# A change to a kernel

A Trainium2 kernel in Tile for eight cores. Each change is traced through the code before it is run; then its result is given, and at the end why.

## The reference

~~~python
import jax, jax.numpy as jnp
from jax import lax
import numpy as np
D_MODEL = 2048
BATCH = 1
SEQ = 256
DEPTH = 1
N_HEADS = 16
HEAD_DIM = 128
ATTN_WIDTH = N_HEADS * HEAD_DIM
MOBA_BLOCK = 256
MOBA_TOPK = 3
Q_CHUNK = 64
CONV_WIDTH = 1024
CONV_KERNEL = 31
D_FF = 5632
LN_EPS = 1e-5
DN_ALPHA = (2 * DEPTH) ** 0.25
DN_BETA = (8 * DEPTH) ** -0.25
IN_SPLITS = [ATTN_WIDTH, ATTN_WIDTH, ATTN_WIDTH, 2 * CONV_WIDTH, D_MODEL, D_MODEL]
IN_COLS = sum(IN_SPLITS)
kernel_name = "moba_conformer_gated_hybrid_deepnorm"
def alibi_slopes():
    return jnp.asarray(np.array([2.0 ** (-8.0 * (h + 1) / N_HEADS) for h in range(N_HEADS)], dtype=np.float32))
def layer_norm(x, g, b):
    xf = x.astype(jnp.float32)
    mu = jnp.mean(xf, -1, keepdims=True)
    var = jnp.mean(jnp.square(xf - mu), -1, keepdims=True)
    return ((xf - mu) * lax.rsqrt(var + LN_EPS)).astype(x.dtype) * g + b
def swiglu(x, wg, wu, wd):
    return (jax.nn.silu(x @ wg) * (x @ wu)) @ wd
def moba_attention(q, k, v):
    B, H, S, Dh = q.shape
    L = MOBA_BLOCK
    nb = -(-S // L)
    pad = ((0, 0), (0, 0), (0, nb * L - S), (0, 0))
    kp = jnp.pad(k, pad)
    vp = jnp.pad(v, pad)
    k_blk = kp.reshape(B, H, nb, L, Dh)
    v_blk = vp.reshape(B, H, nb, L, Dh)
    k_mean = jnp.mean(k_blk.astype(jnp.float32), axis=3)
    q_blk = jnp.arange(S) // L
    gate = jnp.einsum('bhsd,bhnd->bhsn', q.astype(jnp.float32), k_mean)
    past = jnp.arange(nb)[None, :] < q_blk[:, None]
    gate = jnp.where(past, gate, -jnp.inf)
    n_sel = min(MOBA_TOPK, nb)
    _, sel_idx = lax.top_k(gate, n_sel)
    sel_valid = jnp.arange(n_sel)[None, :] < q_blk[:, None]
    scale = HEAD_DIM ** -0.5
    slopes = alibi_slopes()
    sl4 = slopes.reshape(1, H, 1, 1)
    sl5 = slopes.reshape(1, H, 1, 1, 1)
    bi = jnp.arange(B)[:, None, None, None]
    hi = jnp.arange(H)[None, :, None, None]
    def chunk(c):
        t0 = c * Q_CHUNK
        t = t0 + jnp.arange(Q_CHUNK)
        q_c = lax.dynamic_slice_in_dim(q, t0, Q_CHUNK, axis=2)
        idx_c = lax.dynamic_slice_in_dim(sel_idx, t0, Q_CHUNK, axis=2)
        val_c = lax.dynamic_slice_in_dim(sel_valid, t0, Q_CHUNK, axis=0)
        k_sel = k_blk[bi, hi, idx_c]
        v_sel = v_blk[bi, hi, idx_c]
        s_sel = idx_c[..., None] * L + jnp.arange(L)
        sc_sel = jnp.einsum('bhqd,bhqnld->bhqnl', q_c, k_sel).astype(jnp.float32) * scale
        sc_sel = sc_sel - sl5 * (t[:, None, None] - s_sel).astype(jnp.float32)
        sc_sel = jnp.where(val_c[:, :, None], sc_sel, -jnp.inf)
        own0 = (t0 // L) * L
        k_own = lax.dynamic_slice_in_dim(kp, own0, L, axis=2)
        v_own = lax.dynamic_slice_in_dim(vp, own0, L, axis=2)
        s_own = own0 + jnp.arange(L)
        sc_own = jnp.einsum('bhqd,bhld->bhql', q_c, k_own).astype(jnp.float32) * scale
        sc_own = sc_own - sl4 * (t[:, None] - s_own[None, :]).astype(jnp.float32)
        sc_own = jnp.where(s_own[None, :] <= t[:, None], sc_own, -jnp.inf)
        scores = jnp.concatenate([sc_sel.reshape(B, H, Q_CHUNK, n_sel * L), sc_own], axis=-1)
        p = jax.nn.softmax(scores, axis=-1)
        p_sel = p[..., :n_sel * L].reshape(B, H, Q_CHUNK, n_sel, L).astype(v.dtype)
        p_own = p[..., n_sel * L:].astype(v.dtype)
        return (jnp.einsum('bhqnl,bhqnld->bhqd', p_sel, v_sel)
                + jnp.einsum('bhql,bhld->bhqd', p_own, v_own))
    outs = lax.map(chunk, jnp.arange(S // Q_CHUNK))
    return outs.transpose(1, 2, 0, 3, 4).reshape(B, H, S, Dh)
def conformer_conv(u, w_dw, b_dw, ln_g, ln_b, w_pw2):
    a, g = jnp.split(u, 2, axis=-1)
    h = a * jax.nn.sigmoid(g)
    h = lax.conv_general_dilated(h, w_dw, window_strides=(1,), padding=[(CONV_KERNEL - 1, 0)],
                                 dimension_numbers=('NWC', 'WIO', 'NWC'),
                                 feature_group_count=CONV_WIDTH) + b_dw
    h = jax.nn.silu(layer_norm(h, ln_g, ln_b))
    return h @ w_pw2
def token_mixer(h, w_in, conv_dw, conv_db, conv_ln_g, conv_ln_b, w_conv_out, w_attn_out, w_out):
    B, S, _ = h.shape
    z = h @ w_in
    q, k, v, u, ga, gc = jnp.split(z, list(np.cumsum(IN_SPLITS)[:-1]), axis=-1)
    to_heads = lambda t: t.reshape(B, S, N_HEADS, HEAD_DIM).transpose(0, 2, 1, 3)
    o = moba_attention(to_heads(q), to_heads(k), to_heads(v))
    y_attn = o.transpose(0, 2, 1, 3).reshape(B, S, ATTN_WIDTH) @ w_attn_out
    y_conv = conformer_conv(u, conv_dw, conv_db, conv_ln_g, conv_ln_b, w_conv_out)
    merged = jax.nn.sigmoid(ga) * y_attn + jax.nn.sigmoid(gc) * y_conv
    return merged @ w_out
def setup_float32(seed: int = 0) -> dict:
    key = jax.random.key(0)
    ks = jax.random.split(key, 24)
    f32 = jnp.float32
    nrm = lambda k, shape, s: jax.random.normal(k, shape, f32) * s
    gain = lambda k, n: 1.0 + nrm(k, (DEPTH, n), 0.02)
    bias = lambda k, n: nrm(k, (DEPTH, n), 0.02)
    return {
        "x": jax.random.normal(ks[0], (BATCH, SEQ, D_MODEL), f32),
        "ln1_g": gain(ks[1], D_MODEL), "ln1_b": bias(ks[2], D_MODEL),
        "ffn1_wg": nrm(ks[3], (DEPTH, D_MODEL, D_FF), D_MODEL ** -0.5),
        "ffn1_wu": nrm(ks[4], (DEPTH, D_MODEL, D_FF), D_MODEL ** -0.5),
        "ffn1_wd": nrm(ks[5], (DEPTH, D_FF, D_MODEL), DN_BETA * D_FF ** -0.5),
        "w_in": nrm(ks[6], (DEPTH, D_MODEL, IN_COLS), D_MODEL ** -0.5),
        "conv_dw": nrm(ks[7], (DEPTH, CONV_KERNEL, 1, CONV_WIDTH), CONV_KERNEL ** -0.5),
        "conv_db": bias(ks[8], CONV_WIDTH),
        "conv_ln_g": gain(ks[9], CONV_WIDTH), "conv_ln_b": bias(ks[10], CONV_WIDTH),
        "w_conv_out": nrm(ks[11], (DEPTH, CONV_WIDTH, D_MODEL), DN_BETA * CONV_WIDTH ** -0.5),
        "w_attn_out": nrm(ks[12], (DEPTH, ATTN_WIDTH, D_MODEL), DN_BETA * ATTN_WIDTH ** -0.5),
        "w_out": nrm(ks[13], (DEPTH, D_MODEL, D_MODEL), DN_BETA * D_MODEL ** -0.5),
        "ln2_g": gain(ks[14], D_MODEL), "ln2_b": bias(ks[15], D_MODEL),
        "ffn2_wg": nrm(ks[16], (DEPTH, D_MODEL, D_FF), D_MODEL ** -0.5),
        "ffn2_wu": nrm(ks[17], (DEPTH, D_MODEL, D_FF), D_MODEL ** -0.5),
        "ffn2_wd": nrm(ks[18], (DEPTH, D_FF, D_MODEL), DN_BETA * D_FF ** -0.5),
        "ln3_g": gain(ks[19], D_MODEL), "ln3_b": bias(ks[20], D_MODEL),
    }
def reference_float32(x, ln1_g, ln1_b, ffn1_wg, ffn1_wu, ffn1_wd, w_in, conv_dw, conv_db, conv_ln_g, conv_ln_b,
              w_conv_out, w_attn_out, w_out, ln2_g, ln2_b, ffn2_wg, ffn2_wu, ffn2_wd, ln3_g, ln3_b):
    h = x
    for l in range(DEPTH):
        h = layer_norm(DN_ALPHA * h + 0.5 * swiglu(h, ffn1_wg[l], ffn1_wu[l], ffn1_wd[l]), ln1_g[l], ln1_b[l])
        mix = token_mixer(h, w_in[l], conv_dw[l], conv_db[l], conv_ln_g[l], conv_ln_b[l],
                          w_conv_out[l], w_attn_out[l], w_out[l])
        h = layer_norm(DN_ALPHA * h + mix, ln2_g[l], ln2_b[l])
        h = layer_norm(DN_ALPHA * h + 0.5 * swiglu(h, ffn2_wg[l], ffn2_wu[l], ffn2_wd[l]), ln3_g[l], ln3_b[l])
    return h
_drawn_inputs = setup_float32
def setup_float32(seed=0):
    import zlib
    import numpy as np
    out = dict(_drawn_inputs(seed))
    spreads = {}
    factors = {'ln1_g': 2.681,
     'ln1_b': 2.69,
     'conv_db': 8.0,
     'conv_ln_g': 160.699,
     'conv_ln_b': 168.867,
     'ln2_g': 2.757,
     'ln2_b': 2.718,
     'ln3_g': 24.644,
     'ln3_b': 24.365}
    for name, (base, spread) in spreads.items():
        noise = np.random.default_rng([zlib.crc32(name.encode()), seed]).standard_normal(out[name].shape)
        drawn = base * np.exp(spread * noise) if base else spread * noise
        out[name] = __import__('jax').numpy.asarray(drawn.astype(out[name].dtype))
    for name, factor in factors.items():
        out[name] = (out[name] * factor).astype(out[name].dtype)
    return out
def setup_inputs():
    return {k: jnp.asarray(v).astype(jnp.bfloat16) for k, v in setup_float32(0).items()}
def reference(**inputs):
    out = reference_float32(**{k: v.astype(jnp.float32) for k, v in inputs.items()})
    return jax.tree.map(lambda v: v.astype(jnp.bfloat16), out)
~~~

## The kernel

This version passes the check below. Parts that the changes do not touch are left out, as marked.

~~~python
import numpy as np
import concourse.bass as bass
from concourse import mybir
BF = mybir.dt.bfloat16
F32 = mybir.dt.float32
I32 = mybir.dt.int32
ACT = mybir.ActivationFunctionType
OP = mybir.AluOpType
ALPHA = 2.0 ** 0.25
EPS = 1e-5
SCALE = 128.0 ** -0.5
NEG = -1e30
IN_FLIGHT = 1500000, 1100000
ET = mybir.EngineType
EIGHT = ("core_a", "core_b", "hbm")
def input_shard_spec():
    col3 = (None, None, EIGHT)
    row3 = (None, EIGHT, None)
    col2 = (None, EIGHT)
    return {
        "ffn1_wg": col3, "ffn1_wu": col3, "ffn1_wd": row3,
        "ffn2_wg": col3, "ffn2_wu": col3, "ffn2_wd": row3,
# ... lines 23 to 25 left out
    }
def play(steps, inserts=()):
    inserts = sorted(inserts, key=lambda t: t[0])
    n = 0
    for i, step in enumerate(steps):
        while n < len(inserts) and inserts[n][0] <= i:
            inserts[n][1]()
            n += 1
        step()
    for _, fn in inserts[n:]:
        fn()
class Kernel:
# ... lines 38 to 41 left out
    def sb(self, shape, dt, name, tag=None, bufs=None):
        kw = {}
        if tag:
            kw["tag"] = tag
        if bufs:
            kw["bufs"] = bufs
        return self.pool.tile(shape, dt, name=name, **kw)
    def bank(self, shape, dt=F32):
        self.count += 1
        return self.psum.tile(shape, dt, name=f"ps{self.count}", tag="bank", bufs=8)
    def mm(self, out, lhsT, rhs, start, stop, shared=True):
        self.nc.tensor.matmul(out, lhsT=lhsT, rhs=rhs, start=start, stop=stop, skip_group_check=shared)
    def load(self, out, in_, after=None):
        inst = self.nc.sync.dma_start(out=out, in_=in_)
        size = 2 * int(np.prod(out.shape))
        waits = [after] if after is not None else []
        total = size
        for old, n in reversed(self.loads):
            total += n
            if total > IN_FLIGHT[self.calm]:
                waits.append(old)
                break
        for w in waits:
            self.tc.add_manual_dep(inst.ins, w.name,
                                   mybir.DependencyInfo(mybir.DependencyClass.Sync, mybir.DependencyReason.DATA),
                                   reason="weight loads are paced")
        self.loads.append((inst.ins, size))
    def setup(self):
        nc, ins = self.nc, self.ins
        self.loads, self.calm = [], 0
        self.oxt = [self.sb([128, 2048], BF, f"ox{h}") for h in range(2)]
        self.ox = [t[:].rearrange("p (r m t) -> p r m t", m=2, t=128) for t in self.oxt]
        self.xin = self.sb([128, 16, 2, 128], BF, "xin", tag="w_q")
        self.load_first(0, 2)
        self.load_x(2, 4)
        nc.scalar.preload_act_table_set("exp_and_others")
        idf = self.sb([128, 128], F32, "idf")
        self.ident = self.sb([128, 128], BF, "ident")
        nc.gpsimd.memset(idf[:], 0.0)
        nc.gpsimd.affine_select(out=idf[:], in_=idf[:], compare_op=OP.not_equal, fill=1.0, base=0,
                                pattern=[[-1, 128]], channel_multiplier=1)
        self.idf = idf
        self.ones = self.sb([128, 128], BF, "ones")
        nc.vector.memset(self.ones[:], 1.0)
        self.srow = []
        for h in range(2):
            t = self.sb([128, 256], F32, f"srow{h}")
            nc.vector.memset(t[:], 0.0)
            self.srow.append(t)
        nc.vector.tensor_copy(self.ident[:], idf[:])
        self.load_small()
        self.avg = {}
        for d in (2048, 1024):
            self.avg[d] = self.sb([128, 128], F32, f"avg{d}")
            nc.gpsimd.memset(self.avg[d][:], 1.0 / d)
        self.taps = self.sb([128, 4, 8], F32, "taps")
        nc.gpsimd.memset(self.taps[:], 0.0)
        self.hs = self.sb([128, 4, 288], BF, "hs")
        nc.gpsimd.memset(self.hs[:], 0.0)
        s = self.sb
        self.rv = [s([128, 8, 256], BF, f"rv{h}") for h in range(2)]
        self.hx = [s([128, 8, 16, 16], BF, f"hx{h}") for h in range(2)]
        self.cx = [s([128, 8, 128], BF, f"cx{h}") for h in range(2)]
        self.shared = self.rv + self.hx + self.oxt + self.cx + self.srow
    def load_x(self, lo, hi):
        n = hi - lo
        view = self.xin[:].rearrange("p k h d -> p (k h d)")[:, lo * 256:hi * 256]
        self.nc.sync.dma_start(out=view.rearrange("p (h d) -> p h d", h=2),
                               in_=self.ins["x"][0].rearrange("(h p) d -> p h d", p=128)[:, :, lo * 128:hi * 128])
        self.xn.update({k: (view.rearrange("p (h d) -> p h d", h=2), k - lo) for k in range(lo, hi)})
    def load_first(self, lo, hi):
        if lo == 0:
            self.ga, self.ua, self.xn = [], [], {}
            self.load_x(0, 2)
        i, k = lo // 4, lo % 4
        if k == 0:
            self.ga.append(self.sb([128, 4, 768], BF, f"g1a{i}", tag=f"ga{i}"))
            self.ua.append(self.sb([128, 4, 384], BF, f"u1a{i}", tag=f"ua{i}"))
        ks = slice(k, k + hi - lo)
        self.load(self.ga[i][:, ks, 0:448], self.gu_src(1, "wg")[:, lo:hi, 0:448])
        self.load(self.ua[i][:, ks], self.gu_src(1, "wu")[:, lo:hi, 0:384])
    def load_small(self):
        nc, ins = self.nc, self.ins
        rows = self.sb([98, 128], BF, "rows")
        at = 0
        self.vec = {}
        for n, k in (("conv_dw", 31), ("ln1_g", 16), ("ln1_b", 16), ("ln2_g", 16), ("ln2_b", 16),
                     ("conv_db", 1), ("conv_ln_g", 1), ("conv_ln_b", 1)):
            src = ins[n][0, :, 0, :] if n == "conv_dw" else ins[n][0].rearrange("(k p) -> k p", p=128)
            nc.gpsimd.dma_start(out=rows[at:at + k, :], in_=src)
            self.vec[n] = at
            at += k
        self.rows = rows
        self.rows3 = self.sb([8, 2, 256], BF, "rows3")
        for i, n in enumerate(("ln3_g", "ln3_b")):
            nc.gpsimd.dma_start(out=self.rows3[:, i, :], in_=ins[n][0].rearrange("(c j) -> c j", j=256))
        slopes = np.array([[2.0 ** (-8.0 * (2 * r + h + 1) / 16) for h in range(2)] for r in range(8)], np.float32)
        tab = nc.inline_tensor(slopes, name="alibi_slopes")
        self.slope = self.sb([128, 2], F32, "slope")
        pid = nc.gpsimd.partition_id()
        nc.gpsimd.dma_start(out=self.slope[:], in_=tab[bass.ds(pid, 1), :].to_broadcast([128, 2]))
    def gu_src(self, which, n):
        return self.ins[f"ffn{which}_" + n][0].rearrange("(k p) n -> p k n", p=128)
    def load_gu_a(self, which, pieces, after=None):
        if 0 in pieces:
            self.ga, self.ua = [], []
        for i in pieces:
            self.ga.append(self.sb([128, 4, 768], BF, f"g{which}a{i}", tag=f"ga{i}"))
            self.ua.append(self.sb([128, 4, 384], BF, f"u{which}a{i}", tag=f"ua{i}"))
            for k in (0, 2):
                ks = slice(4 * i + k, 4 * i + k + 2)
                self.load(self.ga[i][:, k:k + 2, 0:448], self.gu_src(which, "wg")[:, ks, 0:448],
                          after if k == 0 else None)
                self.load(self.ua[i][:, k:k + 2], self.gu_src(which, "wu")[:, ks, 0:384])
    def load_gu_b(self, which, after=None):
        for i in range(4):
            self.load(self.ga[i][:, :, 448:768], self.gu_src(which, "wu")[:, 4 * i:4 * i + 4, 384:704],
                      after if i == 0 else None)
    def load_gu_c(self, which, after=None):
        self.gb = self.sb([128, 16, 256], BF, f"g{which}b", tag="gb")
        for j in range(4):
            ks = slice(4 * j, 4 * j + 4)
            self.load(self.gb[:, ks], self.gu_src(which, "wg")[:, ks, 448:704], after if j == 0 else None)
    def load_wd(self, which, after=None):
        src = self.ins[f"ffn{which}_wd"][0]
        self.wd = []
        self.wd5 = self.sb([128, 1024], BF, f"wd{which}_5", tag="wd5")
        for c in range(2):
            self.load(self.wd5[64 * c:64 * c + 64], src[384:448, 1024 * c:1024 * c + 1024], after if c == 0 else None)
        for i, lo in enumerate((0, 128, 256, 448, 576)):
            t = self.sb([128, 2048], BF, f"wd{which}_{i}", tag=f"wd{i}")
            for c in range(2):
                cols = slice(1024 * c, 1024 * c + 1024)
                self.load(t[:, cols], src[lo:lo + 128, cols])
            self.wd.append(t)
    def load_mixer(self, names):
        w = self.ins["w_in"][0].rearrange("(k p) n -> p k n", p=128)
        base = {"q": (0, 256), "k": (2048, 256), "v": (4096, 256), "a": (6144, 128), "g": (7168, 128),
                "ga": (8192, 256), "gc": (10240, 256)}
        for item in names:
            name, after = item if isinstance(item, tuple) else (item, None)
            n, j = name[:-1], int(name[-1])
            lo, cols = base[n]
            off = bass.ds(self.pid_sp * cols + lo, cols)
            if n not in self.w:
                if n in ("ga", "gc"):
                    self.w[n] = [self.sb([128, 8, cols], BF, f"w_{n}{i}", tag=f"wd{i + (2 if n == 'gc' else 0)}")[:]
                                 for i in range(2)]
                else:
                    t = self.sb([128, 16, cols], BF, f"w_{n}", tag=f"w_{n}")
                    self.w[n] = [t[:, 0:8], t[:, 8:16]]
# ... lines 193 to 195 left out
    def load_outs(self):
        for n, key, k, tag in (("ao", "w_attn_out", 16, "o0"), ("co", "w_conv_out", 8, "wd4")):
            t = self.sb([128, k, 256], BF, f"w_{n}", tag=tag)
            src = self.ins[key][0].rearrange("(k p) n -> p k n", p=128)
            for j in range(k // 4):
                self.load(t[:, 4 * j:4 * j + 4], src[:, 4 * j:4 * j + 4])
            self.w[n] = t
        self.wo = []
        src = self.ins["w_out"][0]
        wo = self.sb([128, 2, 2048], BF, "w_wo", tag="o2")
        for m in range(2):
            for c in range(2):
                cols = slice(1024 * c, 1024 * c + 1024)
                self.load(wo[:, m, cols], src[m * 128:(m + 1) * 128, cols])
            self.wo.append(wo[:, m])
    def warm(self, n):
        ps = self.bank([128, 128])
        for _ in range(n):
            self.mm(ps[:], self.ones[:], self.ones[:], True, True)
    def constants(self):
        nc, ins = self.nc, self.ins
        ps = self.bank([128, 128], BF)
# ... lines 218 to 244 left out
        for u in range(2):
            nc.vector.tensor_copy(self.place[:, u, 16 * u:16 * u + 16], self.sel[:])
    def ln3_vectors(self):
        nc = self.nc
        spread = self.sb([8, 8, 16], BF, "spread")
        nc.vector.tensor_copy(spread[:], self.ident[0:8, 0:8].unsqueeze(2).to_broadcast([8, 8, 16]))
        ps = self.bank([128, 2, 256])
        self.mm(ps[:].rearrange("p a j -> p (a j)"), spread[:].rearrange("q c t -> q (c t)"),
                self.rows3[:].rearrange("q a j -> q (a j)"), True, True)
        self.ln3 = self.sb([128, 2, 256], BF, "ln3")
        nc.scalar.copy(self.ln3[:], ps[:])
        self.lng3, self.lnb3 = self.ln3[:, 0, :], self.ln3[:, 1, :]
# ... lines 257 to 271 left out
    def c(self, name, k=1):
        at = self.vec[name]
        return self.col[:, at:at + k]
    def bcast(self, dst, src, pattern, **sizes):
        sem = self.sems.pop()
        inc = self.cc.remote_dma_broadcast_einops(dst, src, remote_sem=sem, repeat=pattern, sizes=sizes or None)
        self.cc.wait_inc(sem, inc, acquire=[dst])
    def rstd(self, key, ps, n, fill=lambda: None, between=()):
        nc = self.nc
        v, y, a = (self.sb([128, n], F32, f"v{i}_{key}", tag=f"v{i}_{n}", bufs=2)[:] for i in range(3))
        nc.scalar.activation(a, ps[:, 0:n], ACT.Square)
        fill()
        other = iter(between)
        step = lambda: next(other, lambda: None)()
        nc.vector.scalar_tensor_tensor(out=v, in0=ps[:, n:2 * n], scalar=EPS, in1=a, op0=OP.add, op1=OP.subtract)
        step()
        nc.vector.tensor_scalar(out=v, in0=v, scalar1=EPS, scalar2=None, op0=OP.max)
        step()
        nc.vector.tensor_scalar(out=y.bitcast(I32), in0=v.bitcast(I32), scalar1=-0.5, scalar2=1597463007.0,
                                op0=OP.mult, op1=OP.add)
        for _ in range(2):
            step()
            nc.vector.scalar_tensor_tensor(out=a, in0=y, scalar=-0.5, in1=y, op0=OP.mult, op1=OP.mult)
            step()
            nc.vector.tensor_tensor(out=a, in0=a, in1=v, op=OP.mult)
            step()
            nc.vector.scalar_tensor_tensor(out=y, in0=a, scalar=1.5, in1=y, op0=OP.add, op1=OP.mult)
        for fn in other:
            fn()
        return y
    def conv_stats(self, h, zz):
        nc = self.nc
        st = self.bank([128, 256])
        self.mm(st[:], self.ones[:], zz[:].rearrange("p a t -> p (a t)"), True, True)
        row = self.sb([1, 256], F32, f"row{h}", tag="row")
        nc.scalar.copy(row[:], st[0:1, :])
        self.bcast(self.srow[h][0:8, :], row[:], "R p f -> S (R p) f")
    def out_banks(self):
        return [(lo, n, self.bank([128, n, 128])) for lo, n in ((0, 4), (4, 4), (8, 4), (12, 2), (14, 2))]
    def rs_send(self, key, h, banks, natural=False):
        nc = self.nc
        src = self.sb([128, 2048], BF, f"rs_{key}{h}", tag="rs")
        sem = self.sems.pop()
        inc = 0
        sent = 0
        for b, (lo, n, ps) in enumerate(banks):
            if natural:
                out, in_ = src[:, lo * 128:(lo + n) * 128], ps[:].rearrange("p n t -> p (n t)")
            else:
                out = src[:].rearrange("p (r k t) -> p k r t", k=16, t=16)[:, lo:lo + n]
                in_ = ps[:].rearrange("p k (r t) -> p k r t", t=16)
            last = (nc.scalar.copy if b % 2 == 0 else nc.vector.tensor_copy)(out, in_)
            if natural and b in (1, 2, 4):
                done = lo + n
                inc += self.cc.remote_dma_broadcast_einops(
                    self.rv[h][:, sent // 2:done // 2].rearrange("p x j -> p (x j)"),
                    src[:, sent * 128:done * 128], remote_sem=sem,
                    rearrange="R (S t) n -> S (R t) n", sizes=dict(t=16))
                sent = done
        if not natural:
            inc = self.cc.remote_dma_broadcast_einops(self.rv[h][:], src[:].rearrange("p (r f) -> p r f", r=8),
                                                      remote_sem=sem, rearrange="R (x f) S n -> S (R f) x n",
                                                      sizes=dict(f=16))
        self.cc.wait_inc(sem, inc, acquire=[self.rv[h][:]])
        return last.ins
    def rs_sum(self, h, ps=None):
        onto = ps is not None
        if not onto:
            ps = self.bank([128, 256])
        for u in range(2):
            for b in range(4):
                self.mm(ps[32 * b:32 * b + 32, :], self.place[:, u, :], self.rv[h][:, 2 * b + u, :],
                        u == 0 and not onto, u == 1)
        return ps
    def ln_begin(self, key, h, resid, scale):
        nc = self.nc
        tot = self.rs_sum(h)
        z = self.sb([128, 256], F32, f"z_{key}{h}", tag="z", bufs=2)
        sq = self.sb([128, 256], F32, f"sq_{key}{h}", tag="sq")
        st = self.sb([128, 2, 16], F32, f"st_{key}{h}", tag="st", bufs=2)
        nc.vector.scalar_tensor_tensor(out=z[:], in0=tot[:], scalar=scale, in1=resid, op0=OP.mult, op1=OP.add)
        nc.scalar.activation(sq[:], z[:], ACT.Square)
        for n, t in enumerate((z, sq)):
            nc.vector.tensor_reduce(out=st[:, n, :], in_=t[:].rearrange("p (k t) -> p t k", t=16),
                                    axis=mybir.AxisListType.X, op=OP.add)
        return z, st
    def ln_end(self, key, h, z, st, parts=1, after_center=lambda: None, between=()):
        nc = self.nc
        ps = self.bank([128, 32])
        self.mm(ps[:], self.avg[2048][:], st[:].rearrange("p a t -> p (a t)"), True, True)
        z3 = z[:].rearrange("p (k t) -> p k t", t=16)
        ln = "ln1" if key == "n1" else "ln2"
        mu = self.sb([128, 16], F32, f"mu_{key}{h}", tag="mu16", bufs=2)
        def over_k(ap, n=16):
            return ap.unsqueeze(1).to_broadcast([128, n, 16])
        def over_t(name, lo=0, n=16):
            return self.c(name, 16)[:, lo:lo + n].unsqueeze(2).to_broadcast([128, n, 16])
        def center():
            nc.scalar.copy(mu[:], ps[:, 0:16])
            nc.gpsimd.tensor_tensor(out=z3, in0=z3, in1=over_k(mu[:]), op=OP.subtract)
            nc.gpsimd.tensor_tensor(out=z3, in0=z3, in1=over_t(ln + "_g"), op=OP.mult)
            after_center()
        rstd = self.rstd(f"{key}{h}", ps, 16, center, between=between)
        own = self.sb([128, 256], BF, f"own_{key}{h}")
        own3 = own[:].rearrange("p (k t) -> p k t", t=16)
        n = 16 // parts
        spans = [slice(lo, lo + n) for lo in range(0, 16, n)]
        for at in spans:
            nc.vector.tensor_tensor(out=z3[:, at], in0=z3[:, at], in1=over_k(rstd, n), op=OP.mult)
        for at in spans:
            self.ln_last = nc.vector.tensor_tensor(out=own3[:, at], in0=z3[:, at], in1=over_t(ln + "_b", at.start, n),
                                                   op=OP.add).ins
            self.bcast(self.hx[h][:, :, at, :].rearrange("p r k t -> p r (k t)"), own[:, at.start * 16:at.stop * 16],
                       "R p f -> S p R f")
        return own
    def gu_weights(self, s, i, k):
        j, k4 = k // 4, k % 4
        if i == 5:
            return self.ga[j][:, k4, 384:512]
        if i < 3:
            return (self.ua if s else self.ga)[j][:, k4, i * 128:(i + 1) * 128]
        if s:
            return self.ga[j][:, k4, 512 + (i - 3) * 128:512 + (i - 2) * 128]
        return self.gb[:, k, (i - 3) * 128:(i - 2) * 128]
    def gu_steps(self, i, rhs, ps):
        return [lambda s=s, k=k: self.mm(ps[:, s, :], self.gu_weights(s, i, k), rhs(k), k == 0, k == 15)
                for s in ((0, 1) if i < 3 else (1, 0) if i < 5 else (0,)) for k in range(16)]
    def act_fn(self, i, ps, n, out):
        nc = self.nc
        t = self.sb([128, 256], F32, "gt", tag="gt", bufs=2)
        p = 128 if i < 5 else 64
        nc.scalar.activation(t[0:p, 0:n], ps[0:p, 0, :], ACT.Tanh, scale=0.5)
        if i < 5:
            up = ps[:, 1, :]
        else:
            u = self.sb([64, 128], F32, "u5", tag="u5")
            nc.scalar.copy(u[:], ps[64:128, 0, :])
            up = u[:]
        nc.vector.scalar_tensor_tensor(out=t[0:p, 0:n], in0=t[0:p, 0:n], scalar=1.0, in1=ps[0:p, 0, :], op0=OP.add,
                                       op1=OP.mult)
        nc.vector.tensor_tensor(out=out[0:p], in0=t[0:p, 0:n], in1=up, op=OP.mult)
        if i == 5:
            nc.vector.tensor_tensor(out=out[64:128], in0=t[0:64, 0:n], in1=up, op=OP.mult)
    def down(self, h, natural, inserts=(), early=0):
        banks = self.out_banks()
        steps = []
        tok = slice(h * 128, (h + 1) * 128)
        def add(bank, lo, n, w, a, first, last):
            at, _, ps = bank
            if natural:
                steps.append(lambda: self.mm(ps[:, lo - at:lo - at + n].rearrange("p n t -> p (n t)"), a, w, first, last))
            else:
                for j in range(n):
                    steps.append(lambda j=j: self.mm(ps[:, lo - at + j, :], w[:, j * 128:(j + 1) * 128], a,
                                                     first and lo + j == at, last))
        pair = [(0, 4, 0), (8, 4, 2), (4, 4, 1), (12, 2, 3), (14, 2, 4)] if natural else \
               [(8 * c + n, 1, 2 * c + n // 4 + (n // 6 if c else 0)) for n in range(8) for c in range(2)]
        for lo, n, b in pair:
            c = lo // 8
            rows = slice(64 * c, 64 * c + 64)
            add(banks[b], lo, n, self.wd5[rows, (lo - 8 * c) * 128:(lo - 8 * c + n) * 128], self.act[5][rows, tok], True, False)
        order = [(b, i) for i in range(early) for b in banks]
        order += [(b, i) for b in banks for i in range(early, 5)]
        for b, i in order:
            lo, n, _ = b
            add(b, lo, n, self.wd[i][:, lo * 128:(lo + n) * 128], self.act[i][:, tok], False, i == 4)
        play(steps, inserts)
        return banks
    def proj_steps(self, n, h, ps, cols):
        w, hx = self.w[n], self.hx[h]
        return [lambda k=k, m=m: self.mm(ps[:, m, :], w[k // 8][:, k % 8, m * 128:(m + 1) * 128], hx[:, :, k, :], k == 0, k == 15)
                for m in range(cols // 128) for k in range(16)]
    def attn_scores(self, h):
        nc = self.nc
        nk = 128 * (h + 1)
        ps = self.bank([128, 2, nk])
        for hd in range(2):
            for b in range(h + 1):
                self.mm(ps[:, hd, b * 128:(b + 1) * 128], self.q[h][:, hd, :], self.k[b][:, hd, :], True, True)
        s = self.sb([128, 2, nk], F32, f"s{h}", tag=f"s{h}")
        nc.vector.scalar_tensor_tensor(out=s[:], in0=ps[:], scalar=SCALE, in1=self.bias[:, :, 256 - nk:256],
                                       op0=OP.mult, op1=OP.add)
        mx = self.sb([128, 2], F32, f"mxs{h}")
        nc.vector.tensor_reduce(out=mx[:], in_=s[:], axis=mybir.AxisListType.X, op=OP.max, negate=True)
        sm = self.sb([128, 2], F32, f"sms{h}")
        p = self.sb([128, 2, nk], BF, f"p{h}", tag=f"p{h}")
        for hd in range(2):
            nc.scalar.activation(p[:, hd, :], s[:, hd, :], ACT.Exp, bias=mx[:, hd:hd + 1],
                                 accum_out=sm[:, hd:hd + 1])
        nc.vector.reciprocal(sm[:], sm[:])
        for hd in range(2):
            nc.scalar.activation(p[:, hd, :], p[:, hd, :], ACT.Copy, scale=sm[:, hd:hd + 1])
        self.p[h] = p
    def attn_transpose(self, h):
        nc = self.nc
        nb = h + 1
        vs = self.bank([128, 2, 128], BF)
        for hd in range(2):
            nc.tensor.transpose(vs[:, hd, :], self.vT[h][:, hd, :], self.ident[:])
        v = self.sb([128, 256], BF, f"vn{h}")
        nc.scalar.copy(v[:], vs[:].rearrange("p a t -> p (a t)"))
        self.v[h] = v
        ps = self.bank([128, 2, nb, 128], BF)
        for hd in range(2):
            for b in range(nb):
                nc.tensor.transpose(ps[:, hd, b, :], self.p[h][:, hd, b * 128:(b + 1) * 128], self.ident[:])
        pt = self.sb([128, 2, nb, 128], BF, f"pt{h}", tag=f"pt{h}")
        nc.vector.tensor_copy(pt[:], ps[:])
        self.pt[h] = pt
    def attn_pv(self, h):
        nc = self.nc
        nb = h + 1
        ps = self.bank([128, 2, 128])
        for hd in range(2):
            for b in range(nb):
                self.mm(ps[:, hd, :], self.v[b][:, hd * 128:(hd + 1) * 128], self.pt[h][:, hd, b, :],
                        b == 0, b == nb - 1)
        o = self.sb([128, 2, 128], BF, f"oT{h}")
        nc.scalar.copy(o[:], ps[:])
        self.bcast(self.ox[h], o[:], "R p m t -> S p R m t")
# ... lines 492 to 498 left out
    def conv_shift(self, h, shifts):
        nc, hc = self.nc, self.glu[h]
        copies = []
        for sh in shifts:
            for g in range(4):
                at = 30 + h * 128 - sh
                out, in_ = self.hs[32 * sh:32 * sh + 32, g, at:at + 128], hc[32 * g:32 * g + 32, :]
                copy = nc.gpsimd.tensor_copy if sh == 3 else nc.vector.tensor_copy
                copies.append(lambda copy=copy, out=out, in_=in_: copy(out, in_))
        return copies
    def conv_taps(self, h):
        nc = self.nc
        ps = self.bank([128, 128])
        for m in range(8):
            for g in range(4):
                at = h * 128 + 4 * m
                self.mm(ps[32 * g:32 * g + 32, :], self.cw[:, 8 * g + m, :], self.hs[:, g, at:at + 128], m == 0, m == 7)
        zz = self.sb([128, 2, 128], BF, f"zc{h}")
        nc.scalar.activation(zz[:, 0, :], ps[:], ACT.Identity, bias=self.c("conv_db"))
        nc.scalar.activation(zz[:, 1, :], zz[:, 0, :], ACT.Square)
        self.zc[h] = zz
    def conv_end(self, h, between=()):
        nc = self.nc
        cb = self.bank([128, 256])
        self.mm(cb[:], self.avg[1024][:], self.srow[h][:], True, True)
        n = self.sb([128, 128], F32, f"cn{h}", tag="cn")
        rstd = self.rstd(f"cv{h}", cb, 128, lambda: nc.vector.tensor_tensor(
            out=n[:], in0=self.zc[h][:, 0, :], in1=cb[:, 0:128], op=OP.subtract), between=between)
        nc.vector.scalar_tensor_tensor(out=n[:], in0=n[:], scalar=self.c("conv_ln_g"), in1=rstd,
                                       op0=OP.mult, op1=OP.mult)
        nc.vector.tensor_scalar(out=n[:], in0=n[:], scalar1=self.c("conv_ln_b"), scalar2=None, op0=OP.add)
        self.cn[h] = n
    def conv_end_pool(self, h):
        nc, zc = self.nc, self.zc[h]
        cb = self.bank([128, 256])
        self.mm(cb[:], self.avg[1024][:], self.srow[h][:], True, True)
        v, y, a, n, cs = (self.sb([128, 128], F32, f"cp{i}")[:] for i in range(5))
        mom = self.sb([128, 256], F32, "cpm")
        nc.scalar.copy(mom[:], cb[:])
        p = nc.gpsimd
        p.tensor_tensor(out=n, in0=zc[:, 0, :], in1=mom[:, 0:128], op=OP.subtract)
        p.tensor_tensor(out=a, in0=mom[:, 0:128], in1=mom[:, 0:128], op=OP.mult)
        p.tensor_tensor(out=v, in0=mom[:, 128:256], in1=a, op=OP.subtract)
        p.tensor_scalar(out=v, in0=v, scalar1=0.0, scalar2=EPS, op0=OP.max, op1=OP.add)
        p.tensor_scalar(out=y.bitcast(I32), in0=v.bitcast(I32), scalar1=-0.5, scalar2=1597463007.0,
                        op0=OP.mult, op1=OP.add)
        yield
        for _ in range(2):
            p.tensor_tensor(out=a, in0=y, in1=y, op=OP.mult)
            p.tensor_tensor(out=a, in0=a, in1=v, op=OP.mult)
            p.tensor_scalar(out=a, in0=a, scalar1=-0.5, scalar2=1.5, op0=OP.mult, op1=OP.add)
            p.tensor_tensor(out=y, in0=a, in1=y, op=OP.mult)
        p.tensor_tensor(out=n, in0=n, in1=y, op=OP.mult)
        p.tensor_scalar(out=n, in0=n, scalar1=self.c("conv_ln_g"), scalar2=self.c("conv_ln_b"), op0=OP.mult,
                        op1=OP.add)
        yield
        th = self.sb([128, 128], F32, f"cth{h}", tag="cth")
        nc.scalar.activation(th[:], n, ACT.Tanh, scale=0.5)
        cs = self.sb([128, 128], BF, f"cs{h}")
        p.tensor_tensor(out=a, in0=th[:], in1=n, op=OP.mult)
        self.cs_last = p.tensor_tensor(out=cs[:], in0=a, in1=n, op=OP.add).ins
        self.bcast(self.cx[h][:], cs[:], "R p t -> S p R t")
    def conv_out(self, h):
        nc, n = self.nc, self.cn[h]
# ... lines 563 to 571 left out
    def out_steps(self, n, rhs, nk, m, ps):
        return [lambda k=k: self.mm(ps, self.w[n][:, k, m * 128:(m + 1) * 128], rhs(k), k == 0, k == nk - 1)
                for k in range(nk)]
    def merge(self, h, m, ps):
        nc = self.nc
        ta, tcv = self.tg["ga", h][:, m, :], self.tg["gc", h][:, m, :]
        if m == 0:
            self.mg[h] = self.sb([128, 2, 128], BF, f"mg{h}")
        stt = nc.vector.scalar_tensor_tensor
        return [lambda: stt(out=ta, in0=ta, scalar=1.0, in1=ps[:, 0, :], op0=OP.add, op1=OP.mult),
                lambda: stt(out=tcv, in0=tcv, scalar=1.0, in1=ps[:, 1, :], op0=OP.add, op1=OP.mult),
                lambda: stt(out=self.mg[h][:, m, :], in0=tcv, scalar=0.5, in1=ta, op0=OP.mult, op1=OP.add)]
# ... lines 584 to 590 left out
    def body(self):
# ... lines 592 to 617 left out
        pieces = [(0, 2), (2, 4), (4, 8), (8, 12), (12, 16)]
        transpose_x(0, 2)
        self.warm(6)
        for n, (lo, hi) in enumerate(pieces):
# ... lines 622 to 632 left out
        for h in range(2):
            nc.vector.tensor_scalar(out=xa[h][:].rearrange("p (k t) -> p k t", t=16),
                                    in0=xt[:, :, bass.ds(self.pid_dve * 16 + h * 128, 16)],
                                    scalar1=ALPHA, scalar2=None, op0=OP.mult)
        def gu1(i, h, inserts=()):
            ps = self.bank([128, 2, 128])
            play(self.gu_steps(i, lambda k: xt[:, k, h * 128:(h + 1) * 128], ps), inserts)
            self.act_fn(i, ps, 128, self.act[i][:, h * 128:(h + 1) * 128])
        own, own2, zst = [None, None], [None, None], {}
        def begin(key, h, resid, scale):
            zst[key, h] = self.ln_begin(key, h, resid, scale)
# ... lines 644 to 653 left out
        gu1(4, 1, [(16, lambda: begin("n1", 0, xa[0][:], 0.25))])
        banks = self.down(1, False, [(14, lambda: end1(0))])
        sent = self.rs_send("n1", 1, banks)
        self.load_mixer([("k0", self.ln_last), ("k1", sent), "v0", "v1", "ga0", "ga1"])
        self.q, self.k, self.v, self.vT, self.p, self.pt, self.zc, self.tg, self.mg, self.cn, self.glu = ({} for _ in range(11))
        def qkv(h, n, inserts=()):
            ps = self.bank([128, 2, 128])
            play(self.proj_steps(n, h, ps[:], 256), inserts)
            t = self.sb([128, 2, 128], BF, f"{n}{h}")
            nc.scalar.copy(t[:], ps[:])
            getattr(self, {"v": "vT"}.get(n, n))[h] = t
        def ug(h, inserts=()):
            ps = self.bank([128, 2, 128])
            steps = self.proj_steps("a", h, ps[:, 0:1], 128) + self.proj_steps("g", h, ps[:, 1:2], 128)
            play(steps, inserts)
            self.conv_glu(h, ps)
        def gate(h, n, inserts=()):
            ps = self.bank([128, 2, 128])
            play(self.proj_steps(n, h, ps, 256), inserts)
            self.gates(h, ps, n)
        def aout(h, inserts=(), among=None):
            ps = [self.bank([128, 2, 128]) for _ in range(2)]
            steps = []
            for m in range(2):
                steps += self.out_steps("ao", lambda k: self.ox[h][:, k // 2, k % 2, :], 16, m, ps[m][:, 0, :])
                steps += self.out_steps("co", lambda k: self.cx[h][:, k, :], 8, m, ps[m][:, 1, :])
            if among is None:
                play(steps, list(inserts) + [(24, lambda: play(self.merge(h, 0, ps[0])))])
                play(self.merge(h, 1, ps[1]))
                return
            play(steps[:12], inserts)
            among([lambda: play(steps[12:24])] + self.merge(h, 0, ps[0])
                  + [lambda: play(steps[24:])] + self.merge(h, 1, ps[1]))
        def end2(h, **kw):
            own2[h] = self.ln_end("n2", h, *zst["n2", h], **kw)
        def ow(h, inserts=()):
            banks = self.out_banks()
            steps = []
            for m in range(2):
                for lo, n, ps in banks:
                    for j in range(n):
                        steps.append(lambda j=j, lo=lo, ps=ps, m=m: self.mm(
                            ps[:, j, :], self.wo[m][:, (lo + j) * 128:(lo + j + 1) * 128], self.mg[h][:, m, :],
                            m == 0 and j == 0, m == 1))
            play(steps, inserts)
            return self.rs_send("n2", h, banks)
        ha = [self.sb([128, 256], F32, f"ha{h}") for h in range(2)]
        ug(0)
        qkv(0, "q", [(16, lambda: begin("n1", 1, xa[1][:], 0.25))])
        qkv(0, "k", [(8, lambda: end1(1, after_center=lambda: play(self.conv_shift(0, (3,))),
                                      between=self.conv_shift(0, (0, 1, 2))))])
        self.calm = 1
        self.load_mixer([("gc0", self.ln_last), "gc1"])
        self.load_outs()
        self.load_gu_a(2, (0, 1, 2))
        qkv(0, "v", [(8, lambda: self.attn_scores(0)), (24, lambda: self.conv_taps(0))])
        gate(0, "ga", [(16, lambda: self.conv_stats(0, self.zc[0]))])
        ug(1, [(0, lambda: self.attn_transpose(0))])
        play(self.conv_shift(1, (3,)))
        qkv(1, "q", [(0, lambda: self.attn_pv(0)), (2, lambda: self.conv_end(0, self.conv_shift(1, (0, 1, 2))))])
        qkv(1, "k", [(24, lambda: self.conv_taps(1))])
        for h in range(2):
            nc.gpsimd.tensor_scalar(out=ha[h][:], in0=own[h][:], scalar1=ALPHA, scalar2=None, op0=OP.mult)
        qkv(1, "v", [(3, lambda: self.conv_stats(1, self.zc[1])), (3, lambda: self.conv_out(0)),
                     (8, lambda: self.attn_scores(1))])
        conv1 = self.conv_end_pool(1)
        gate(0, "gc", [(16, lambda: next(conv1))])
        aout(0, [(0, lambda: self.attn_transpose(1)), (22, lambda: self.attn_pv(1))])
        next(conv1)
        ow(0)
        gate(1, "ga", [(16, lambda: next(conv1, None))])
        self.load_gu_a(2, (3,), self.cs_last)
        self.load_gu_b(2)
        gate(1, "gc", [(18, lambda: begin("n2", 0, ha[0][:], 0.5))])
        aout(1, among=lambda ops: end2(0, parts=2, between=ops))
        self.load_gu_c(2, self.ln_last)
        self.load_wd(2)
        ow(1)
        self.ln3_vectors()
        self.warm(8)
        self.act = [self.sb([128, 256], BF, f"act2_{i}", tag=f"act{i}") for i in range(6)]
        def gu2(i, h, inserts=()):
            ps = self.bank([128, 2, 128])
            play(self.gu_steps(i, lambda k: self.hx[h][:, :, k, :], ps), inserts)
            self.act_fn(i, ps, 128, self.act[i][:, h * 128:(h + 1) * 128])
        hnb = self.sb([128, 256], BF, "hnb")
        def natural(h):
            ps = self.bank([128, 2, 128], BF)
            v = self.sb([128, 2, 128], BF, f"op{h}", tag="op")
            nc.gpsimd.tensor_copy(v[:].rearrange("p m (c t) -> p m c t", t=16),
                                  own2[h][:].rearrange("p (c m t) -> p m c t", m=2, t=16))
            for m in range(2):
                nc.tensor.transpose(ps[:, m, :], v[:, m], self.ident[:])
            t = self.sb([128, 256], F32, f"hn{h}", tag=f"xa{h}")
            nc.scalar.activation(t[:], ps[:].rearrange("p m t -> p (m t)"), ACT.Copy, scale=ALPHA)
            if h == 1:
                nc.scalar.copy(hnb[:], ps[:].rearrange("p m t -> p (m t)"))
            return t
        gu2(0, 0)
        gu2(1, 0)
# ... lines 754 to 758 left out
        def final_a(h):
            z = self.sb([128, 256], F32, f"z_n3{h}", tag="z", bufs=2)
            sq = self.sb([128, 256], F32, f"sq_n3{h}", tag="sq")
            st = self.sb([128, 2], F32, f"st_n3{h}")
            if h == 1:
                self.rs_sum(h, zps)
            tot = self.rs_sum(h)
            nc.vector.scalar_tensor_tensor(out=z[:], in0=tot[:], scalar=0.25, in1=hn[h][:], op0=OP.mult, op1=OP.add,
                                           accum_out=st[:, 0:1])
            if h == 1:
                nc.scalar.activation(sq[:], zps[:], ACT.Square, scale=0.25, accum_out=st[:, 1:2])
            else:
                nc.scalar.activation(sq[:], z[:], ACT.Square, accum_out=st[:, 1:2])
            zst[h] = z, st
        def final_b(h):
            z, st = zst[h]
            ps = self.bank([128, 2])
            self.mm(ps[:], self.same[:].rearrange("p c t -> p (c t)"), st[:], True, True)
            mu = self.sb([128, 1], F32, f"mu{h}")
            def center():
                nc.vector.scalar_tensor_tensor(out=z[:], in0=z[:], scalar=mu[:], in1=self.lng3, op0=OP.subtract,
                                               op1=OP.mult)
            nc.vector.tensor_copy(mu[:], ps[:, 0:1])
            if h == 0:
                rstd = self.rstd(f"n3{h}", ps, 1, center)
            else:
                nv, rstd = (self.sb([128, 1], F32, f"nv{i}")[:] for i in range(2))
                nc.vector.scalar_tensor_tensor(out=nv, in0=mu[:], scalar=mu[:], in1=ps[:, 1:2], op0=OP.mult,
                                               op1=OP.subtract)
                nc.vector.tensor_scalar(out=nv, in0=nv, scalar1=0.0, scalar2=None, op0=OP.min)
                nc.scalar.activation(nv, nv, ACT.Ln, bias=self.eps[:], scale=-1.0)
                center()
                nc.scalar.activation(rstd, nv, ACT.Exp, scale=-0.5)
            y = self.sb([128, 256], BF, f"y{h}")
            nc.vector.scalar_tensor_tensor(out=y[:], in0=z[:], scalar=rstd, in1=self.lnb3, op0=OP.mult, op1=OP.add)
            parts = 4 if h else 1
            n = 8 // parts
            for i in range(parts):
                cols = slice(256 * n * i, 256 * n * (i + 1))
                self.bcast(self.oxt[h][:, cols], y[16 * n * i:16 * n * (i + 1), :], "R (c t) j -> S (R t) (c j)",
                           t=16, j=256, c=n)
                (nc.sync if i % 2 == 0 else nc.scalar).dma_start(
                    out=self.out[0, h * 128:(h + 1) * 128, cols], in_=self.oxt[h][:, cols])
        self.rs_send("n3", 0, self.down(0, True), True)
        gu2(0, 1)
        gu2(1, 1)
        hn[1] = natural(1)
        gu2(2, 1, [(24, lambda: final_a(0))])
        gu2(5, 1)
        gu2(3, 1, [(24, lambda: final_b(0))])
        gu2(4, 1)
        b1 = self.down(1, True)
        nc.scalar.preload_act_table_set("natural_log_exp_and_others")
        self.rs_send("n3", 1, b1, True)
        zps = self.bank([128, 256])
        for i in range(2):
            self.mm(zps[:], self.resid[:, i, :], hnb[:], i == 0, False)
        self.warm(22)
        final_a(1)
        final_b(1)
# ... lines 819 to 823 left out
~~~

## The check

Each version is built for the chip and then run in the instruction-level simulator with its race detector on. The run must end, and the outputs must be finite and agree with the reference within bounds. A version can fail by a data race, a semaphore race, a deadlock, NaN or inf, wrong values, a read of memory that it has not written, or a refusal by the build. The simulator fills memory that was never written with NaN and refuses most reads of bytes that still belong to an earlier tile. Tile gives a tile its slot at its first write; tiles of one tag take their slots in the order in which the code first writes them, while other ready work may be reordered; a deadlock over slots is found when the kernel is built.

## Change 1, to the kernel above

~~~diff
--- before.py
+++ after.py
@@ -85,15 +85,13 @@
         nc.vector.memset(self.ones[:], 1.0)
         self.srow = []
         for h in range(2):
-            t = self.sb([128, 256], F32, f"srow{h}")
-            nc.vector.memset(t[:], 0.0)
-            self.srow.append(t)
+            self.srow.append(self.sb([8, 2, 256], BF, f"srow{h}"))
         nc.vector.tensor_copy(self.ident[:], idf[:])
         self.load_small()
-        self.avg = {}
-        for d in (2048, 1024):
-            self.avg[d] = self.sb([128, 128], F32, f"avg{d}")
-            nc.gpsimd.memset(self.avg[d][:], 1.0 / d)
+        self.avg = self.sb([128, 128], F32, "avg")
+        nc.gpsimd.memset(self.avg[:], 1.0 / 2048)
+        self.avg_conv = self.sb([8, 128], BF, "avg_conv")
+        nc.gpsimd.memset(self.avg_conv[:], 1.0 / 1024)
         self.taps = self.sb([128, 4, 8], F32, "taps")
         nc.gpsimd.memset(self.taps[:], 0.0)
         self.hs = self.sb([128, 4, 288], BF, "hs")
@@ -153,10 +151,10 @@
                 self.load(self.ga[i][:, k:k + 2, 0:448], self.gu_src(which, "wg")[:, ks, 0:448],
                           after if k == 0 else None)
                 self.load(self.ua[i][:, k:k + 2], self.gu_src(which, "wu")[:, ks, 0:384])
-    def load_gu_b(self, which, after=None):
-        for i in range(4):
+    def load_gu_b(self, which, pieces=range(4), after=None):
+        for i in pieces:
             self.load(self.ga[i][:, :, 448:768], self.gu_src(which, "wu")[:, 4 * i:4 * i + 4, 384:704],
-                      after if i == 0 else None)
+                      after if i == pieces[0] else None)
     def load_gu_c(self, which, after=None):
         self.gb = self.sb([128, 16, 256], BF, f"g{which}b", tag="gb")
         for j in range(4):
@@ -303,9 +301,16 @@
         nc = self.nc
         st = self.bank([128, 256])
         self.mm(st[:], self.ones[:], zz[:].rearrange("p a t -> p (a t)"), True, True)
-        row = self.sb([1, 256], F32, f"row{h}", tag="row")
-        nc.scalar.copy(row[:], st[0:1, :])
-        self.bcast(self.srow[h][0:8, :], row[:], "R p f -> S (R p) f")
+        row = self.sb([1, 2, 256], BF, f"row{h}", tag="row")
+        nc.vector.tensor_copy(row[:, 0, :], st[0:1, :])
+        nc.vector.tensor_tensor(out=row[:, 1, :], in0=st[0:1, :], in1=row[:, 0, :], op=OP.subtract)
+        self.bcast(self.srow[h][:].rearrange("q a f -> q (a f)"), row[:].rearrange("p a f -> p (a f)"),
+                   "R p f -> S (R p) f")
+    def conv_moments(self, h):
+        cb = self.bank([128, 256])
+        for i in range(2):
+            self.mm(cb[:], self.avg_conv[:], self.srow[h][:, i, :], i == 0, i == 1)
+        return cb
     def out_banks(self):
         return [(lo, n, self.bank([128, n, 128])) for lo, n in ((0, 4), (4, 4), (8, 4), (12, 2), (14, 2))]
     def rs_send(self, key, h, banks, natural=False):
@@ -358,7 +363,7 @@
     def ln_end(self, key, h, z, st, parts=1, after_center=lambda: None, between=()):
         nc = self.nc
         ps = self.bank([128, 32])
-        self.mm(ps[:], self.avg[2048][:], st[:].rearrange("p a t -> p (a t)"), True, True)
+        self.mm(ps[:], self.avg[:], st[:].rearrange("p a t -> p (a t)"), True, True)
         z3 = z[:].rearrange("p (k t) -> p k t", t=16)
         ln = "ln1" if key == "n1" else "ln2"
         mu = self.sb([128, 16], F32, f"mu_{key}{h}", tag="mu16", bufs=2)
@@ -519,8 +524,7 @@
         self.zc[h] = zz
     def conv_end(self, h, between=()):
         nc = self.nc
-        cb = self.bank([128, 256])
-        self.mm(cb[:], self.avg[1024][:], self.srow[h][:], True, True)
+        cb = self.conv_moments(h)
         n = self.sb([128, 128], F32, f"cn{h}", tag="cn")
         rstd = self.rstd(f"cv{h}", cb, 128, lambda: nc.vector.tensor_tensor(
             out=n[:], in0=self.zc[h][:, 0, :], in1=cb[:, 0:128], op=OP.subtract), between=between)
@@ -530,8 +534,7 @@
         self.cn[h] = n
     def conv_end_pool(self, h):
         nc, zc = self.nc, self.zc[h]
-        cb = self.bank([128, 256])
-        self.mm(cb[:], self.avg[1024][:], self.srow[h][:], True, True)
+        cb = self.conv_moments(h)
         v, y, a, n, cs = (self.sb([128, 128], F32, f"cp{i}")[:] for i in range(5))
         mom = self.sb([128, 256], F32, "cpm")
         nc.scalar.copy(mom[:], cb[:])
@@ -682,8 +685,8 @@
                 play(self.merge(h, 1, ps[1]))
                 return
             play(steps[:12], inserts)
-            among([lambda: play(steps[12:24])] + self.merge(h, 0, ps[0])
-                  + [lambda: play(steps[24:])] + self.merge(h, 1, ps[1]))
+            among([lambda: play(steps[12:24])] + self.merge(h, 0, ps[0]) + [lambda: play(steps[24:])])
+            play(self.merge(h, 1, ps[1]))
         def end2(h, **kw):
             own2[h] = self.ln_end("n2", h, *zst["n2", h], **kw)
         def ow(h, inserts=()):
@@ -707,7 +710,7 @@
         self.load_outs()
         self.load_gu_a(2, (0, 1, 2))
         qkv(0, "v", [(8, lambda: self.attn_scores(0)), (24, lambda: self.conv_taps(0))])
-        gate(0, "ga", [(16, lambda: self.conv_stats(0, self.zc[0]))])
+        gate(0, "ga", [(24, lambda: self.conv_stats(0, self.zc[0]))])
         ug(1, [(0, lambda: self.attn_transpose(0))])
         play(self.conv_shift(1, (3,)))
         qkv(1, "q", [(0, lambda: self.attn_pv(0)), (2, lambda: self.conv_end(0, self.conv_shift(1, (0, 1, 2))))])
@@ -721,20 +724,26 @@
         aout(0, [(0, lambda: self.attn_transpose(1)), (22, lambda: self.attn_pv(1))])
         next(conv1)
         ow(0)
-        gate(1, "ga", [(16, lambda: next(conv1, None))])
+        gate(1, "ga", [(16, lambda: next(conv1, None)), (16, self.ln3_vectors)])
         self.load_gu_a(2, (3,), self.cs_last)
-        self.load_gu_b(2)
+        self.load_gu_b(2, (0, 1))
         gate(1, "gc", [(18, lambda: begin("n2", 0, ha[0][:], 0.5))])
         aout(1, among=lambda ops: end2(0, parts=2, between=ops))
-        self.load_gu_c(2, self.ln_last)
+        self.load_gu_b(2, (2, 3), self.ln_last)
+        self.load_gu_c(2)
         self.load_wd(2)
         ow(1)
-        self.ln3_vectors()
-        self.warm(8)
+        self.warm(6)
         self.act = [self.sb([128, 256], BF, f"act2_{i}", tag=f"act{i}") for i in range(6)]
         def gu2(i, h, inserts=()):
             ps = self.bank([128, 2, 128])
-            play(self.gu_steps(i, lambda k: self.hx[h][:, :, k, :], ps), inserts)
+            if i == 0 and h == 0:
+                steps = [lambda k=k, s=s: self.mm(ps[:, s, :], self.gu_weights(s, i, k), self.hx[h][:, :, k, :],
+                                                  k == 0 and s == 0, k == 15)
+                         for lo in (0, 8) for s in range(2) for k in range(lo, lo + 8)]
+            else:
+                steps = self.gu_steps(i, lambda k: self.hx[h][:, :, k, :], ps)
+            play(steps, inserts)
             self.act_fn(i, ps, 128, self.act[i][:, h * 128:(h + 1) * 128])
         hnb = self.sb([128, 256], BF, "hnb")
         def natural(h):
@@ -799,7 +808,7 @@
                            t=16, j=256, c=n)
                 (nc.sync if i % 2 == 0 else nc.scalar).dma_start(
                     out=self.out[0, h * 128:(h + 1) * 128, cols], in_=self.oxt[h][:, cols])
-        self.rs_send("n3", 0, self.down(0, True), True)
+        self.rs_send("n3", 0, self.down(0, True, early=4), True)
         gu2(0, 1)
         gu2(1, 1)
         hn[1] = natural(1)
~~~

### Trace

1. The diff, in order.
 - `setup`: `srow{h}` goes from [128,256] F32 with a Vector memset to [8,2,256] BF with none. The `avg` dictionary becomes one F32 tile plus `avg_conv` [8,128] BF.
 - `load_gu_b`: gains `pieces` ahead of `after`.
 - `conv_stats`: the row becomes [1,2,256] BF, written by two Vector operations and broadcast as 512 elements.
 - `conv_moments`: new; one bank, two matmuls. `conv_end` and `conv_end_pool` use it.
 - `ln_end`: reads `self.avg`.
 - `aout`: second merge moved after `among`.
 - `conv_stats(0)`: insert 16 becomes 24.
 - `ln3_vectors`: moved into `gate(1,"ga")`.
 - `load_gu_b(2)`: split in two; `ln_last` moves from `load_gu_c` to the second half.
 - `warm(8)` becomes `warm(6)`.
 - `gu2(0,0)`: new matmul order.
 - `down(0, True)`: gets `early=4`.

2. Who writes `srow` now? The memset covered 128 partitions because the old matmul contracted over 128. The new one contracts over `self.avg_conv[:]`, 8 partitions, and `self.srow[h][:, i, :]`, also 8. The broadcast pattern "R p f -> S (R p) f" has R=8 and p=1, so core 0 writes partition 0, core 3 partition 3 and core 7 partition 7, each 512 bf16 = 1024 bytes. That is 8 × 512 elements, exactly the tile. The read is ordered by `wait_inc(sem, inc, acquire=[dst])`, whose dst is the whole tile.

3. Could a peer's write reach `srow` while another tile owns those bytes, since no local first write remains in `setup`? `rv`, `hx` and `cx` are likewise made with no local write there, and `srow` stays in `self.shared = self.rv + self.hx + self.oxt + self.cx + self.srow`. What the omitted `run`/`kernel` lines do with that list is not printed. Nothing printed treats `srow` differently from `rv`, and each `srow[h]` is received once, so there is no second write to race with a reader.

4. The new Vector operations in `conv_stats`: `tensor_copy(row[:, 0, :], st[0:1, :])` takes PSUM F32 to SBUF BF. `tensor_tensor` has in0 in PSUM and in1 in SBUF. The Trainium skill's PSUM page allows a VectorE instruction at most one tensor input from PSUM; there is exactly one. The output is SBUF, so the 4-byte PSUM write rule does not apply. The second operation reads what the first wrote on the same engine, which the Trainium skill's Vector page says is not safe by the drain alone; Tile generates the semaphore for that read-after-write. With tag "row", the second row can reuse the slot only after the first broadcast has read it; Tile's release covers that, and the first broadcast depends on nothing that comes after it.

5. Values: high part plus remainder keeps roughly 16 significant bits of each sum. 1/1024 is a power of two, exact in bf16. `cb` = Σ over 8 cores of (hi+lo)/1024, accumulated in fp32: i=0 start, i=1 stop, one [128,256] region of 1024 bytes. Columns 0:128 are the mean and 128:256 the mean square, as `rstd` with n=128 and `mom[:, 128:256]` expect. A relative error near 2^-17 is far below that of `zz`, which is already bf16. No finite-value error of size arises here.

6. Renames: printed uses of `avg` are `self.avg[:]` in `ln_end` and `self.avg_conv[:]`, both written by Pool memsets in `setup`. Whether the left-out constants or conv_out lines index the old dictionary is not visible. The same holds for a first-FFN call of `load_gu_b` in the omitted body: with only `which`, `range(4)` and `pieces[0]` = 0 behave as before.

7. The load split. Before the first half, `load_gu_a(2, (0,1,2))` and `load_gu_a(2, (3,), ...)` have appended four `ga` tiles. Pieces (0,1) write columns 448:768 of `ga[0]`, `ga[1]`; pieces (2,3) write `ga[2]`, `ga[3]`. All four are filled before `gu2(5,0)` or `gu2(3,0)` needs them. The wait of piece 2 is on `self.ln_last`, set by `end2(0)` just above. Does `end2(0)` or the `aout(1)` work inside it need a load queued behind piece 2 on sync? It uses "ao", "co", `ox`, `cx` and `z`, all loaded or received earlier, so no cycle forms. `load_gu_c` lost its explicit wait but sits behind piece 2, and its slot "gb" is released by the ffn1 readers under Tile's tracking.

8. `aout(1)`: `ops` is 1 + 3 + 1 = 5 entries. `rstd` calls `step` 2 + 6 = 8 times; the last three fall to the no-op default, so no entry is lost. `steps[24:]` is therefore issued before `play(self.merge(h, 1, ps[1]))`. `mg[1]` is created by `merge(h, 0, ...)`, evaluated first. `ow(1)` reads `mg[1]` afterwards. Open banks: two of `aout` and the 32-column statistics bank, under eight.

9. `ln3_vectors` at step 16: inserts sort by position and stay stable, so the third `next(conv1, None)` runs first and still sets `cs_last`. The matmul reads `ident` and `rows3`, both from `setup`; its [128,2,256] F32 result is 2048 bytes, one bank, drained by a scalar copy. That copy may queue behind the Tanh of `conv1`, whose Pool chain needs only `cb` and `mom` from earlier. The wait ends. `ln3` has its own tag, so nothing overwrites it before `final_b`.

10. `conv_stats(0)` at 24 still follows `conv_taps(0)`, which sets `zc[0]`, and precedes `conv_end(0)`. Semaphores are popped in program order, the same on every core, and the number of broadcasts is unchanged.

11. `gu2(0,0)`: two groups now interleave in one bank. Order: s0 k0–7, s1 k0–7, s0 k8–15, s1 k8–15. Would a second start wipe s0's bits at k8? Start is `k == 0 and s == 0`, so only the very first matmul clears. The Trainium skill's PSUM page gives precisely this idiom: later groups on disjoint columns find their bits clear and overwrite. s1 k0 writes columns 128:256, bits clear, overwrite; s0 k8 finds its bits set and adds; s1 k15 adds the last term. `shared=True` skips the group check. `lambda k=k, s=s` binds both. Each slice `hx[0][:, :, k, :]` is covered by the `parts=2` broadcasts.

12. `down(0, True, early=4)`: the five `pair` entries each start their own bank. Then i=0..3 goes over five banks (20 matmuls) and i=4 over five (stop): every bank gets its wd5 term and five others once. Five banks are held longer; three remain, and the evacuations in `rs_send` wait on these matmuls and on earlier work.

13. Space: `srow` keeps 1024 bytes, `avg_conv` takes 256 where 512 stood, `row` keeps 1024. The pool shrinks.

14. Weighing: no printed line yields a fault. The riskiest new access is the interleaved accumulation in `gu2(0,0)`, closed by `k == 0 and s == 0`; next is the unseeded `srow`, closed by eight one-partition writes behind `acquire=[dst]`. The remaining doubt lies in omitted uses of `avg`, `load_gu_b` and `self.shared`. The forecast is that the version passes.

Verdict before the run: it passes the check (chance of passing: 87 in 100).

### Result

The version passed the check.

## Why change 1 passed

A near version gave wrong values:

~~~text
AssertionError: relative error 9.017788e-02 > 2e-2
assert 0.09017788125595319 < 0.02
~~~

From that version to this one:

~~~diff
--- before.py
+++ after.py
@@ -738,7 +738,10 @@
         def gu2(i, h, inserts=()):
             ps = self.bank([128, 2, 128])
-            steps = self.gu_steps(i, lambda k: self.hx[h][:, :, k, :], ps)
             if i == 0 and h == 0:
-                steps = steps[0:8] + steps[16:24] + steps[8:16] + steps[24:32]
+                steps = [lambda k=k, s=s: self.mm(ps[:, s, :], self.gu_weights(s, i, k), self.hx[h][:, :, k, :],
+                                                  k == 0 and s == 0, k == 15)
+                         for lo in (0, 8) for s in range(2) for k in range(lo, lo + 8)]
+            else:
+                steps = self.gu_steps(i, lambda k: self.hx[h][:, :, k, :], ps)
             play(steps, inserts)
             self.act_fn(i, ps, 128, self.act[i][:, h * 128:(h + 1) * 128])
~~~

The easiest place to break was `gu2(0, 0)`. Its two accumulation groups, `ps[:, 0, :]` and `ps[:, 1, :]`, share one 2 KiB bank and now interleave in halves of eight k. By the PSUM page of the Trainium skill, a `first_mm` matmul clears the has_written bits of the whole bank in the quadrants it writes, and a later matmul without the flag overwrites where the bit is clear.

The near version reordered the steps of `gu_steps`, whose start is `k == 0` for either s. Its order was s0 k0–7, s1 k0–7, s0 k8–15, s1 k8–15. The start at s1 k0 cleared the bits of columns 0:128, so s0 k8 overwrote the gate's first eight terms instead of adding to them. The result was finite and wrong: `relative error 9.017788e-02 > 2e-2`.

`k == 0 and s == 0` leaves a single start. s1 k0 finds its bits clear and overwrites; s0 k8 finds its bits set and adds. In the unchanged order s0 finishes before s1 starts, so two starts do no harm there. `shared=True` sets `skip_group_check`, so the values alone show such a fault.

On a chip. No chip run of this version is shown, and a pass in the simulator leaves that open.

The trace in hindsight. The forecast was right. Step 11 decided it: it asked whether a second start wipes s0's bits and closed that with `k == 0 and s == 0`, which the near version's message confirms. Recounted: the five entries and eight `step` calls of step 8, the 20 matmuls of step 12 and the 1024 bytes of step 2 hold. Step 9 has two details wrong: the `ln3_vectors` matmul reads `spread`, which Vector copies from `ident`, and not `ident` itself, and the Pool chain of `conv1` also reads `zc[1]`; both are written earlier, so its conclusion stands. Steps 3 and 6 left doors open on omitted lines (`run`, other uses of `avg`, the first `load_gu_b` call); the pass settles them for the simulator. Step 5's error size is an estimate, borne out only within the check's bound.

To carry over. When matmuls of two accumulation groups sharing one PSUM bank and quadrants are interleaved, check that only the first matmul issued there has the start flag; interleaving groups that used to run one after the other, each with its own start, without changing their flags, loses partial sums.
